# A change to a kernel

A Trainium2 kernel in Tile for eight cores. Each change is traced through the code before it is run; then its result is given, and at the end why.

## The inputs

From the reference program:

~~~python
D_MODEL = 1024
BATCH = 1
SEQ = 512
DEPTH = 1
PLE_DIM = 256
D_CONV = 512
CONV_A_WIDTH = 3
N_HEADS = 4
HEAD_K = 128
HEAD_V = 128
D_DN_K = N_HEADS * HEAD_K
D_DN_V = N_HEADS * HEAD_V
CONV_DN_WIDTH = 3
CHUNK = 64
D_FF = 4 * D_MODEL
EPS = 1e-6
SPLITS = (D_CONV, D_CONV, D_CONV, 2 * D_DN_K + D_DN_V, D_DN_V,
          N_HEADS, N_HEADS, N_HEADS, N_HEADS, D_MODEL, D_MODEL)
D_IN_PROJ = sum(SPLITS)
kernel_name = "hybrid_gated_conv_deltanet_encoder_block"
_drawn_inputs = setup_float32
def setup_float32(seed: int = 0) -> dict:
    key = jax.random.key(0)
    ks = jax.random.split(key, 24)
    L = DEPTH
    f32 = jnp.float32
    def dense(k, fan_in, fan_out):
        return jax.random.normal(k, (L, fan_in, fan_out), f32) * fan_in ** -0.5
    def gain(k, n):
        return 1.0 + 0.02 * jax.random.normal(k, (L, n), f32)
    a_log_f = jnp.log(jax.random.uniform(ks[5], (L, N_HEADS), f32, 1.0, 16.0))
    a_log_b = jnp.log(jax.random.uniform(ks[6], (L, N_HEADS), f32, 1.0, 16.0))
    def dt_bias(k):
        u = jax.random.uniform(k, (L, N_HEADS), f32)
        dt = jnp.exp(u * (jnp.log(0.1) - jnp.log(0.001)) + jnp.log(0.001))
        return dt + jnp.log(-jnp.expm1(-dt))
    return {
        "x": jax.random.normal(ks[0], (BATCH, SEQ, D_MODEL), f32),
        "p": jax.random.normal(ks[1], (DEPTH, BATCH, SEQ, PLE_DIM), f32),
        "g_mix": gain(ks[2], D_MODEL),
        "w_in": dense(ks[3], D_MODEL, D_IN_PROJ),
        "conv_a": jax.random.normal(ks[4], (L, CONV_A_WIDTH, D_CONV), f32) * CONV_A_WIDTH ** -0.5,
        "conv_qkv": jax.random.normal(ks[7], (L, CONV_DN_WIDTH, 2 * D_DN_K + D_DN_V), f32) * CONV_DN_WIDTH ** -0.5,
        "a_log_f": a_log_f,
        "a_log_b": a_log_b,
        "dt_bias_f": dt_bias(ks[8]),
        "dt_bias_b": dt_bias(ks[9]),
        "g_dn_norm": gain(ks[10], HEAD_V),
        "w_a_out": dense(ks[11], D_CONV, D_MODEL),
        "w_dn_out": dense(ks[12], D_DN_V, D_MODEL),
        "w_o": dense(ks[13], D_MODEL, D_MODEL),
        "g_ffn": gain(ks[14], D_MODEL),
        "w_ff1": dense(ks[15], D_MODEL, D_FF),
        "w_ff2": dense(ks[16], D_FF, D_MODEL),
        "g_ple": gain(ks[17], D_MODEL),
        "w_ple_gate": dense(ks[18], D_MODEL, D_MODEL),
        "w_ple_proj": dense(ks[19], PLE_DIM, D_MODEL),
        "g_final": 1.0 + 0.02 * jax.random.normal(ks[20], (D_MODEL,), f32),
    }
def setup_float32(seed=0):
    import zlib
    import numpy as np
    out = dict(_drawn_inputs(seed))
    spreads = {}
    factors = {'g_mix': 2.929,
     'a_log_f': 24.317,
     'g_dn_norm': 35.199,
     'g_ffn': 13.674,
     'g_ple': 200.0,
     'g_final': 25.949,
     'dt_bias_f': 51.32,
     'w_ple_gate': 24.48,
     'p': 8.0,
     'w_ple_proj': 8.0}
    for name, (base, spread) in spreads.items():
        noise = np.random.default_rng([zlib.crc32(name.encode()), seed]).standard_normal(out[name].shape)
        drawn = base * np.exp(spread * noise) if base else spread * noise
        out[name] = __import__('jax').numpy.asarray(drawn.astype(out[name].dtype))
    for name, factor in factors.items():
        out[name] = (out[name] * factor).astype(out[name].dtype)
    return out
def setup_inputs():
    return {k: jnp.asarray(v).astype(jnp.bfloat16) for k, v in setup_float32(0).items()}
~~~

## The kernel

This version passes the check below. Parts that the changes do not touch are left out, as marked.

~~~python
import numpy as np
import ml_dtypes
import concourse.bass as bass
import concourse.tile as tile
from concourse import mybir
BF = mybir.dt.bfloat16
F32 = mybir.dt.float32
F16 = mybir.dt.float16
SYNC = mybir.DependencyInfo(mybir.DependencyClass.Sync, mybir.DependencyReason.DATA)
NOSYNC = mybir.DependencyInfo(mybir.DependencyClass.NoSync, mybir.DependencyReason.DATA)
ACT = mybir.ActivationFunctionType
# ... lines 12 to 17 stand in the diff
        "w_ff1": (None, None, eight),
        "w_ff2": (None, eight, None),
    }
def _tables():
    i = np.arange(128)
    j_, i_ = np.meshgrid(i, i, indexing="ij")
    ident = (j_ == i_).astype(np.float32)
    anti = (j_ + i_ == 127).astype(np.float32)
    incl = (i_ >= j_).astype(np.float32)
    masks = []
    for b in (1, 2, 4, 8, 16, 32, 64):
        same = (j_ // (2 * b)) == (i_ // (2 * b))
        masks.append((same & ((j_ // b) % 2 == 0) & ((i_ // b) % 2 == 1)).astype(np.float32))
    fold = ((j_ % 64) == (i_ % 64)).astype(np.float32)
    low = (j_ > i_).astype(np.float32)
    perms = np.stack([ident, anti], axis=1).astype(ml_dtypes.bfloat16)
    bf = np.stack([incl, low, fold] + masks, axis=1).astype(ml_dtypes.bfloat16)
    return perms, bf
def kernel(tc, ins, outs):
# ... lines 37 to 41 left out
    w_in = ins["w_in"][0].rearrange("(k p) c -> p k c", p=128)
    from contextlib import ExitStack
    with ExitStack() as es:
        sb = es.enter_context(tc.sbuf_pool(name="sb", bufs=1))
        pp = es.enter_context(tc.psum_pool(name="pp", bufs=1))
        def T(name, shape, dt=BF):
            return sb.tile(shape, dt, name=name)
        def TT(name, shape, dt, tag, bufs):
            return sb.tile(shape, dt, name=name, tag=tag, bufs=bufs)
        def PS(shape, dt=F32, tag="ps"):
            return pp.tile(shape, dt, name=tag, tag=tag, bufs={"ps": 4, "pq": 2, "pf": 2}[tag])
# ... lines 53 to 55 left out
        rec_g = T("rec_g", [128, 8, 4, 32])
        rec_o = T("rec_o", [128, 8, 64])
        rec_h = [T(f"rec_h{i}", [128, 8, 2, 64]) for i in range(H_PIECES)]
        rec_f = [T(f"rec_f{i}", [128, 8, len(p), 64]) for i, p in enumerate(F_PIECES)]
# ... lines 60 to 65 left out
        def table(name, after=()):
            p = nc.scalar.preload_act_table_set(name)
            for a in after:
                tc.add_manual_dep(p.ins, a.ins.name, NOSYNC, reason="table order")
            def use(a):
                tc.add_manual_dep(a.ins, p.ins.name, NOSYNC, reason="table order")
                return a
            return use
        with tc.manual_schedule(engines={mybir.EngineType.SP}):
# ... lines 75 to 86 left out
            def keep_warm(n, width):
                for _ in range(n):
                    nc.tensor.matmul(ps_w[:, 0:width], lhsT=warm[:, 0:128], rhs=warm[:, 0:width], start=True, stop=True)
# ... lines 90 to 102 left out
            nc.gpsimd.dma_start(out=rows[40:48, :], in_=ins["g_ple"][0].rearrange("(k c) -> k c", c=128))
            nc.gpsimd.dma_start(out=rows[48:49, :], in_=ins["g_dn_norm"][:, :])
            wq = {}
            w_qkv = TT("w_qkv", [128, 3, 8, 128], BF, "s_q", 1)
            w_bxcz = TT("w_bxcz", [128, 4, 8, 128], BF, "s_b", 1)
            w_ab = T("w_ab", [128, 8, 16])
            cb = T("cb", [128, 10, 128])
            for i, (nm, off) in enumerate((("k", 2048), ("q", 1536), ("v", 2560))):
                wq[nm] = w_qkv[:, i]
                nc.sync.dma_start(out=wq[nm], in_=w_in[:, :, bass.ds(off + hd * 128, 128)])
                if i == 0:
                    nc.sync.dma_start(out=w_ab[:], in_=w_in[:, :, 3584:3600])
                    nc.sync.dma_start(out=cb[:], in_=t_bf[:])
            for i, (nm, off) in enumerate((("b", 0), ("x", 1024), ("c", 512), ("z", 3072))):
                wq[nm] = w_bxcz[:, i]
                nc.sync.dma_start(out=wq[nm], in_=w_in[:, :, bass.ds(off + hd * 128, 128)])
            wg = {}
            w_gate2 = TT("w_gate2", [128, 2, 8, 256], BF, "s_g", 1)
            for i, (nm, off) in enumerate((("ga", 3600), ("gd", 4624))):
                wg[nm] = w_gate2[:, i]
                nc.sync.dma_start(out=wg[nm], in_=w_in[:, :, bass.ds(off + hd * 256, 256)])
            w_a = T("w_a", [128, 4, 1024])
            nc.sync.dma_start(out=w_a[:], in_=ins["w_a_out"][0].rearrange("(k p) c -> p k c", p=128))
            w_d = T("w_d", [128, 4, 1024])
            nc.sync.dma_start(out=w_d[:], in_=ins["w_dn_out"][0].rearrange("(k p) c -> p k c", p=128))
            x_own = T("x_own", [64, 1024])
            p_own = T("p_own", [64, 256])
            for s in range(2):
                st = pid * 32 if s == 0 else 480 - pid * 32
                nc.sync.dma_start(out=x_own[32 * s:32 * s + 32, :], in_=ins["x"][0, bass.ds(st, 32), :])
                nc.sync.dma_start(out=p_own[32 * s:32 * s + 32, :], in_=ins["p"][0, 0, bass.ds(st, 32), :])
            gf = T("gf", [128, 512])
            for s in range(2):
                src = ins["g_final"][512 * s:512 * s + 512]
                nc.sync.dma_start(out=gf[64 * s:64 * s + 64, :], in_=src.unsqueeze(0).to_broadcast([64, 512]))
            w_o = T("w_o", [128, 8, 1024])
            nc.sync.dma_start(out=w_o[:], in_=ins["w_o"][0].rearrange("(k p) c -> p k c", p=128))
        ident = cp[:, 0, :]
        perm = T("perm", [128, 128], F16)
        nc.vector.tensor_copy(perm[:], cp[:, bass.ds(dr, 1), :].rearrange("p o c -> p (o c)"))
        incl, low = cb[:, 0, :], cb[:, 1, :]
# ... lines 144 to 150 stand in the diff
        eps_t = T("eps_t", [128, 1], F32)
        nc.vector.memset(eps_t[:], EPS)
        xT = TT("xT", [128, 8, 512], F16, "s_xT", 1)
# ... lines 154 to 156 left out
        perm_n = T("perm_n", [128, 4, 128], F16)
        ln_exp = []
        def stat(n):
            junk = TT(f"junk{n}", [128, 1024], BF, "f2k", 6)
            if n % 2 == 0:
                nc.scalar.activation(junk[:], x_sb[n], ACT.Square, accum_out=ssq[:, n:n + 1])
# ... lines 163 to 165 left out
        def normalize(hf):
            hs = slice(2 * hf, 2 * hf + 2)
            tab_ln(nc.scalar.activation(lnx[:, hs], ssq[:, hs], ACT.Ln, scale=1.0 / 1024, bias=eps_t[:]))
            ln_exp.append(tab_ln(nc.scalar.activation(rx[:, hs], lnx[:, hs], ACT.Exp, scale=-0.5)))
            for n in (2 * hf, 2 * hf + 1):
                if hf == 0:
                    nc.scalar.activation(perm_n[:, n, :], perm[:], ACT.Copy, scale=rx[:, n:n + 1])
                else:
                    nc.vector.tensor_scalar(out=perm_n[:, n, :], in0=perm[:], scalar1=rx[:, n:n + 1], scalar2=None, op0=ALU.mult)
        def transposes(hf):
            for k in range(8):
                ps = PS([128, 256], tag=("ps", "pf")[k % 2])
                for n in range(2):
                    nc.tensor.matmul(ps[:, 128 * n:128 * n + 128], lhsT=x_sb[2 * hf + n][:, 128 * k:128 * k + 128],
# ... lines 180 to 186 stand in the diff
        ps = PS([128, 36], BF)
        nc.tensor.transpose(ps[:], rows1[:], ident[0:36, 0:36])
        tap2 = T("tap2", [128, 2, 3, 12], F32)
# ... lines 190 to 195 left out
        diag = T("diag", [128, 4, 3, 128], F16)
        for j in range(3):
            nc.vector.tensor_scalar(out=diag[:, 1, j, :], in0=ident, scalar1=taps[:, j, 1:2], scalar2=None, op0=ALU.mult)
        for t in (0, 2):
            for j in range(3):
                nc.gpsimd.tensor_scalar(diag[:, t, j, :], ident, taps[:, j, t:t + 1], None, op0=ALU.mult)
        gm = T("gm", [128, 8], F32)
        ps = PS([128, 8], BF)
        nc.tensor.transpose(ps[:], rows0[:], ident[0:8, 0:8])
        nc.vector.tensor_copy(gm[:], ps[:])
        ps = PS([128, 16])
        nc.tensor.matmul(ps[:], lhsT=ones_b[0:1, :], rhs=sc_row[:], start=True, stop=True)
        sc_all = T("sc_all", [128, 16], F32)
        nc.vector.tensor_copy(sc_all[:], ps[:])
# ... lines 210 to 229 stand in the diff
        nc.gpsimd.tensor_copy(tapa[:, 12:24].rearrange("p (j h) -> p j h", h=4), pc[:, 0:12].rearrange("p (j h) -> p j h", h=4)[:, ::-1, :])
        taps_a = T("taps_a", [128, 3], F32)
# ... lines 232 to 275 stand in the diff
                nc.tensor.matmul(ps_ab[:, n, :], lhsT=xT[:, k, 128 * n:128 * n + 128], rhs=w_ab[:, k, :],
                                 start=(k == 0), stop=(k == 7))
        sp_in = T("sp_in", [128, 2, 4], F32)
        nc.vector.tensor_scalar(out=sp_in[:, 0], in0=ps_ab[:, :, bass.ds(4 * dr + hd + 8, 1)].rearrange("p n o -> p (n o)"),
# ... lines 280 to 285 stand in the diff
        nc.vector.tensor_scalar(out=gpos[:], in0=sp[:, 0:4], scalar1=nega[:], scalar2=6.0e4, op0=ALU.mult, op1=ALU.min)
# ... lines 287 to 305 stand in the diff
        nr2b = T("nr2b", [128, 4], F32)
        NT = T("NT", [128, 4, 128], F16)
        nm_all = TT("nm_all", [128, 7, 4, 128], F16, "big", 1)
        nm = [nm_all[:, l] for l in range(7)]
# ... lines 310 to 344 stand in the diff
                ps = PS([128, 2, 128])
                for n in range(2):
# ... lines 347 to 352 stand in the diff
                    for n in range(2):
                        if g == 0:
                            nc.tensor.matmul(ps[:, n, :], lhsT=ident, rhs=X[g][:, n, :], start=True, stop=False)
                        nc.tensor.matmul(ps[:, n, :], lhsT=P[g][:, n, :], rhs=Y[g][:, n, :], start=(g == 1), stop=True)
                    Xn = TT(f"X{l}{g}", [128, 2, 128], F16, f"X{g}", 2)
                    if g == 0:
                        nc.scalar.activation(Xn[:], ps[:], ACT.Copy)
                    else:
                        nc.vector.tensor_tensor(Xn[:], ps[:], X[g][:], ALU.add)
                    X[g] = Xn
            for g in range(2):
                ps = PS([128, 2, 128])
                for n in range(2):
                    nc.tensor.matmul(ps[:, n, :], lhsT=Y[g][:, n, :], rhs=P[g][:, n, :], start=True, stop=True)
# ... lines 367 to 426 stand in the diff
            nc.tensor.matmul(ps[:], lhsT=P[n // 2][:, n % 2, :], rhs=vk[:, n, :], start=True, stop=True)
            if n % 2 == 0:
# ... lines 429 to 442 stand in the diff
                nc.tensor.matmul(ps[:], lhsT=MT[:, n - 1, :], rhs=S[-1][:], start=False, stop=True)
# ... lines 444 to 454 stand in the diff
            for n in (2 * g, 2 * g + 1):
                s = slice(128 * (n % 2), 128 * (n % 2) + 128)
# ... lines 457 to 490 stand in the diff
        cc.wait_inc(cc.sems[1], inc, acquire=[rec_o[:]])
        tab_ln2 = table("natural_log_exp_and_others", exp_tanh)
# ... lines 493 to 507 stand in the diff
            eng(t[:, :, 32:64], rec_e[:, 1:8:2, m, ::-1])
            return t
        def act_copy(o, i):
            return nc.scalar.activation(o, i, ACT.Copy)
        zg = T("zg", [128, 4, 64])
# ... lines 513 to 522 stand in the diff
            nc.tensor.transpose(ps[:, k, :], p_own[:, 128 * k:128 * k + 128], ident[0:64, 0:64])
        nc.vector.tensor_copy(pT[:], ps[:])
        osq = T("osq", [128, 256])
        nc.scalar.activation(osq[:], os_[:].rearrange("p h c -> p (h c)"), ACT.Square)
        ps = PS([128, 256])
        nc.tensor.matmul(ps[:], lhsT=ones_b[:], rhs=osq[:], start=True, stop=True)
# ... lines 529 to 535 stand in the diff
        nc.vector.tensor_tensor(yd[:], oz[:], ro[:].rearrange("p (h c) -> p h c", h=4), ALU.mult)
        ya = unpack("ya", 0, nc.vector.tensor_copy)
        sg = T("sg", [128, 2, 8, 64])
# ... lines 539 to 549 stand in the diff
            for mm in range(4):
                m = 4 * g + mm
                for k in range(4):
                    nc.tensor.matmul(ps[:, mm, :], lhsT=w_a[:, k, 128 * m:128 * m + 128], rhs=ya[:, k, :], start=(k == 0), stop=(k == 3))
            nc.vector.tensor_tensor(ma[:, 4 * g:4 * g + 4], ps[:], sg[:, 0, 4 * g:4 * g + 4], ALU.mult)
        md = TT("md", [128, 8, 64], F32, "f2k", 6)
        mg = T("mg", [128, 8, 64])
        for g in range(4):
            ps = PS([128, 2, 64])
            gs = slice(2 * g, 2 * g + 2)
# ... lines 560 to 563 left out
            nc.vector.tensor_tensor(md[:, gs], ps[:], sg[:, 1, gs], ALU.mult)
            nc.vector.tensor_tensor(mg[:, gs], md[:, gs], ma[:, gs], ALU.add)
        h1 = T("h1", [128, 8, 64], F32)
        hsq = T("hsq", [128, 8, 2, 64])
        for g in range(H_PIECES):
            gs = slice(2 * g, 2 * g + 2)
            ps = PS([128, 2, 64], tag=("pq", "pf")[g % 2])
            for mm in range(2):
                m = 2 * g + mm
                nc.tensor.matmul(ps[:, mm, :], lhsT=x_own[:, 128 * m:128 * m + 128], rhs=ident[0:64, 0:64], start=True, stop=False)
                for k in range(8):
                    nc.tensor.matmul(ps[:, mm, :], lhsT=w_o[:, k, 128 * m:128 * m + 128], rhs=mg[:, k, :], start=False, stop=(k == 7))
# ... lines 576 to 584 stand in the diff
            nc.tensor.matmul(ps[:, 0:64], lhsT=ones_b[:], rhs=hsq[:, k, 0, :], start=(k == 0), stop=(k == 7))
        for k in range(8):
            nc.tensor.matmul(ps[:, 64:65], lhsT=hsq[:, k].rearrange("p a c -> p (a c)"), rhs=ones_b[:, 0:1], start=(k == 0), stop=(k == 7))
        rh = T("rh", [128, 65], F32)
        nc.vector.tensor_scalar(out=rh[:], in0=ps[:], scalar1=1.0 / 1024, scalar2=EPS, op0=ALU.mult, op1=ALU.add)
        h1r = T("h1r", [128, 8, 64])
        nc.vector.tensor_tensor(h1r[:], h1[:], rh[:, 0:64].unsqueeze(1).to_broadcast([128, 8, 64]), ALU.mult)
        r2c = T("r2c", [128, 1], F32)
        nc.vector.reciprocal(r2c[:], rh[:, 64:65])
        rh4 = T("rh4", [128, 1], F32)
        nc.vector.scalar_tensor_tensor(out=rh4[:], in0=rh[:, 64:65], scalar=4.0 * EPS, in1=rh[:, 64:65], op0=ALU.mult, op1=ALU.mult)
        ps_f = [PS([128, 512], tag="ps") for m in range(4)]
        def ffn1(g):
            for m in range(4):
                for kk in range(2):
                    k = 2 * g + kk
                    nc.tensor.matmul(ps_f[m][:], lhsT=w_1[:, k, 128 * m:128 * m + 128], rhs=rec_h[g][:, :, kk, :],
# ... lines 602 to 604 left out
        w_2 = TT("w_2", [128, 4, 1024], BF, "s_x", 1)
        load_after(w_2, ins["w_ff2"][0], last_h)
        w_gt = []
        for i, tag in enumerate(("s_xT", "s_g")):
            t = TT(f"w_g{i}", [128, 4, 1024], BF, tag, 1)
            load_after(t, ins["w_ple_gate"][0, 512 * i:512 * i + 512], last_h)
            w_gt.append(t)
        fa = TT("fa", [128, 4, 512], BF, "big", 1)
        for m in range(4):
            r = TT(f"fr{m}", [128, 512], F32, "f2k", 6)
# ... lines 615 to 620 left out
            else:
                nc.scalar.activation(fa[:, m, :], r[:], ACT.Square)
# ... lines 623 to 628 left out
        for d, m in order:
# ... lines 630 to 632 left out
            if m == 3:
                i, j = piece_of[d]
                src = psd[d][:].rearrange("p (s c) -> p s c", c=64)
# ... lines 636 to 648 left out
        ps = PS([128, 512], tag="ps")
# ... lines 650 to 665 left out
        def gate(i):
# ... lines 667 to 706 left out
        for c in range(2):
            cs = slice(256 * c, 256 * c + 256)
# ... lines 709 to 716 left out
        ps = PS([128, 2])
# ... lines 718 to 725 left out
        for c in range(2):
            cs = slice(256 * c, 256 * c + 256)
# ... lines 728 to 730 left out
        for c in range(2):
            for h in range(2):
                for s in range(2):
                    col = slice(512 * h + 256 * c, 512 * h + 256 * c + 256)
                    if s == 0:
                        dst = out[0, 0:256, col].rearrange("(R r) c -> r R c", r=32)
                        src = rec_y[c][64 * h:64 * h + 32, :, :]
                    else:
                        dst = out[0, 256:512, col].rearrange("(R r) c -> r R c", r=32)
                        src = rec_y[c][64 * h + 32:64 * h + 64, ::-1, :]
                    (nc.sync, nc.scalar, nc.gpsimd, nc.sync)[2 * h + s].dma_start(out=dst, in_=src)
~~~

## The check

Each version is built for the chip and then run in the instruction-level simulator with its race detector on. The run must end, and the outputs must be finite and agree with the reference within bounds. A version can fail by a data race, a semaphore race, a deadlock, NaN or inf, wrong values, a read of memory that it has not written, or a refusal by the build. The simulator fills memory that was never written with NaN and refuses most reads of bytes that still belong to an earlier tile. Tile gives a tile its slot at its first write; tiles of one tag take their slots in the order in which the code first writes them, while other ready work may be reordered; a deadlock over slots is found when the kernel is built.

## Change 1, to the kernel above

~~~diff
--- before.py
+++ after.py
@@ -12,6 +12,7 @@
 ALU = mybir.AluOpType
 GROUPS = [list(range(8))]
 EPS = 1e-6
+FILL = (500, 900, 260, 700, 500, 450, 250, 400, 300, 300, 300)
 def input_shard_spec():
     eight = ("core_a", "core_b", "hbm")
     return {
@@ -144,7 +145,9 @@
         fold_f = T("fold_f", [128, 128], F32)
         nc.gpsimd.tensor_copy(fold_f[:], cb[:, 2, :])
         ones_b = T("ones_b", [128, 128])
-        nc.gpsimd.memset(ones_b[:], 1.0)
+        nc.vector.memset(ones_b[:], 1.0)
+        one_t = T("one_t", [128, 1], F32)
+        nc.vector.memset(one_t[:], 1.0)
         half = T("half", [128, 8], F32)
         nc.vector.memset(half[:, 0:4], 0.5)
         nc.vector.memset(half[:, 4:8], -0.5)
@@ -180,7 +183,7 @@
                                      rhs=perm_n[:, 2 * hf + n, :], start=True, stop=True)
                 keep_warm(1, 256)
                 dst = xT[:, k, 256 * hf:256 * hf + 256]
-                if k in (1, 4, 7):
+                if k in ((1, 3, 5, 7) if hf == 0 else (1, 3, 5)):
                     ln_exp.append(nc.scalar.activation(dst, ps[:], ACT.Copy, scale=gm[:, k:k + 1]))
                 else:
                     nc.vector.tensor_scalar(out=dst, in0=ps[:], scalar1=gm[:, k:k + 1], scalar2=None, op0=ALU.mult)
@@ -210,20 +213,28 @@
         sc2 = T("sc2", [128, 2], F32)
         nc.vector.tensor_copy(sc2[:], sc_all[:, bass.ds(4 * dr + hd, 2, 8)])
         dtb = sc2[:, 1:2]
-        keep_warm(14, 512)
+        keep_warm(9, 512)
         for n in range(4):
             stat(n)
         normalize(0)
-        transposes(0)
         normalize(1)
         nega = T("nega", [128, 1], F32)
         ln_exp.append(tab_ln(nc.scalar.activation(nega[:], sc2[:, 0:1], ACT.Exp)))
+        pe_order = tc.manual_schedule(engines={mybir.EngineType.PE})
+        pe_order.__enter__()
+        transposes(0)
         transposes(1)
         tab_sp = table("softplus", ln_exp)
+        def split(name, src, n):
+            hi = T(name + "_hi", [128, n])
+            nc.vector.tensor_copy(hi[:], src)
+            lo = T(name + "_lo", [128, n])
+            nc.vector.tensor_tensor(lo[:], src, hi[:], ALU.subtract)
+            return hi, lo
         ps = PS([128, 64], BF, tag="pq")
         nc.tensor.transpose(ps[:], rows[:], ident[0:64, 0:64])
         pc = T("pc", [128, 64], F32)
-        nc.scalar.activation(pc[:], ps[:], ACT.Copy)
+        nc.vector.tensor_copy(pc[:], ps[:])
         g_ffn, g_ple, g_dn = pc[:, 32:40], pc[:, 40:48], pc[:, 48:49]
         tapa = T("tapa", [128, 24], F32)
         nc.gpsimd.tensor_copy(tapa[:, 0:12], pc[:, 0:12])
@@ -232,44 +243,46 @@
         nc.gpsimd.tensor_copy(taps_a[:], tapa[:, bass.ds(dr * 12 + hd, 3, 4)])
         for j in range(3):
             nc.gpsimd.tensor_scalar(diag[:, 3, j, :], ident, taps_a[:, j:j + 1], None, op0=ALU.mult)
-        def split(name, src, n):
-            hi = T(name + "_hi", [128, n])
-            nc.vector.tensor_copy(hi[:], src)
-            lo = T(name + "_lo", [128, n])
-            nc.vector.tensor_tensor(lo[:], src, hi[:], ALU.subtract)
-            return hi, lo
-        def rows_of(ps, parts, rhs):
-            for n in range(4):
-                for i, p in enumerate(parts):
-                    nc.tensor.matmul(ps[:, 128 * n:128 * n + 128], lhsT=p[:, n:n + 1].to_broadcast([128, 128]),
-                                     rhs=rhs, start=(i == 0), stop=(i == len(parts) - 1))
-        def proj(w, lo, hi, tag):
-            ps = PS([128, hi - lo], tag=tag)
-            for k in range(8):
-                nc.tensor.matmul(ps[:], lhsT=w[:, k, :], rhs=xT[:, k, lo:hi], start=(k == 0), stop=(k == 7))
-            return ps
-        act = {}
+        jobs = []
+        def fill(ns):
+            while ns > 0 and jobs:
+                try:
+                    ns -= next(jobs[0])
+                except StopIteration:
+                    jobs.pop(0)
+        def finish(job):
+            while job in jobs:
+                fill(1)
+        def matmuls(shape, tag, calls, done, dt=F32):
+            ps = PS(shape, dt, tag=tag)
+            todo = calls(ps)
+            for i, (cols, kw) in enumerate(todo):
+                nc.tensor.matmul(**kw)
+                if i == len(todo) - 1:
+                    done(ps)
+                yield cols * 0.52
+        def proj(w, lo, hi, tag, done):
+            return matmuls([128, hi - lo], tag, lambda ps: [
+                (hi - lo, dict(out=ps[:], lhsT=w[:, k, :], rhs=xT[:, k, lo:hi], start=(k == 0), stop=(k == 7))) for k in range(8)], done)
+        def run(job):
+            for _ in job:
+                pass
+        act, pre = {}, {}
         exp_tanh = []
-        def qkv(nm, t, tag, halves):
-            pre = T(f"pre_{nm}", [128, 514], F16)
-            nc.gpsimd.memset(pre[:, 0:1], 0.0)
-            nc.gpsimd.memset(pre[:, 513:514], 0.0)
-            o = T(f"act_{nm}", [128, 512], F16)
-            act[nm] = o
-            cuts = ((0, 256), (256, 512)) if halves else ((0, 512),)
-            for lo, hi in cuts:
-                ps = proj(wq[nm], lo, hi, tag)
-                if lo == 0:
-                    nc.scalar.activation(pre[:, 1 + lo:1 + hi], ps[:], ACT.Copy)
-                else:
-                    nc.vector.tensor_copy(pre[:, 1 + lo:1 + hi], ps[:])
-            for lo, hi in cuts:
-                pc2 = PS([128, hi - lo], tag=tag)
-                for j in range(3):
-                    nc.tensor.matmul(pc2[:], lhsT=diag[:, t, j, :], rhs=pre[:, lo + j:hi + j], start=(j == 0), stop=(j == 2))
-                th = TT(f"th_{nm}", [128, hi - lo], F32, "th_k" if halves else "f2k", 2 if halves else 6)
-                exp_tanh.append(tab_exp(nc.scalar.activation(th[:], pc2[:], ACT.Tanh)))
-                nc.vector.scalar_tensor_tensor(out=o[:, lo:hi], in0=th[:], scalar=1.0, in1=pc2[:], op0=ALU.add, op1=ALU.mult)
+        for nm_ in ("k", "q", "v"):
+            pre[nm_] = T(f"pre_{nm_}", [128, 514], F16)
+            nc.gpsimd.memset(pre[nm_][:, 0:1], 0.0)
+            nc.gpsimd.memset(pre[nm_][:, 513:514], 0.0)
+            act[nm_] = T(f"act_{nm_}", [128, 512], F16)
+        kT, qT, vT = act["k"], act["q"], act["v"]
+        def conv_silu(nm, t, lo, hi, tag, name, bufs):
+            def done(ps):
+                th = TT(f"th_{nm}", [128, hi - lo], F32, name, bufs)
+                exp_tanh.append(tab_exp(nc.scalar.activation(th[:], ps[:], ACT.Tanh)))
+                nc.vector.scalar_tensor_tensor(out=act[nm][:, lo:hi], in0=th[:], scalar=1.0, in1=ps[:], op0=ALU.add, op1=ALU.mult)
+            return matmuls([128, hi - lo], tag, lambda ps: [
+                (hi - lo, dict(out=ps[:], lhsT=diag[:, t, j, :], rhs=pre[nm][:, lo + j:hi + j], start=(j == 0), stop=(j == 2))) for j in range(3)], done)
+        run(proj(wq["k"], 0, 256, "ps", lambda ps: nc.vector.tensor_copy(pre["k"][:, 1:257], ps[:])))
         ps_ab = PS([128, 4, 16], tag="pq")
         for n in range(4):
             for k in range(8):
@@ -280,6 +293,7 @@
                                 scalar1=dtb, scalar2=None, op0=ALU.add)
         nc.vector.tensor_scalar(out=sp_in[:, 1], in0=ps_ab[:, :, bass.ds(4 * dr + hd, 1)].rearrange("p n o -> p (n o)"),
                                 scalar1=-1.0, scalar2=None, op0=ALU.mult)
+        tab_sp = table("softplus", ln_exp)
         sp = T("sp", [128, 8], F32)
         tab_exp = table("exp_and_others", [tab_sp(nc.scalar.activation(sp[:], sp_in[:].rearrange("p a n -> p (a n)"), ACT.Softplus))])
         gpos = T("gpos", [128, 4], F32)
@@ -287,19 +301,36 @@
         g_low = T("g_low", [128, 4, 128], F16)
         for n in range(4):
             nc.vector.tensor_scalar(out=g_low[:, n, :], in0=low, scalar1=gpos[:, n:n + 1], scalar2=None, op0=ALU.mult)
+        run(proj(wq["k"], 256, 512, "ps", lambda ps: nc.vector.tensor_copy(pre["k"][:, 257:513], ps[:])))
         g16 = T("g16", [128, 4], F16)
         nc.vector.tensor_copy(g16[:], gpos[:])
         beta = T("beta", [128, 4], F32)
         exp_tanh.append(tab_exp(nc.scalar.activation(beta[:], sp[:, 4:8], ACT.Exp, scale=-1.0)))
         nbeta = T("nbeta", [128, 4], F32)
-        nc.vector.tensor_scalar(out=nbeta[:], in0=beta[:], scalar1=-1.0, scalar2=None, op0=ALU.mult)
+        nc.gpsimd.tensor_scalar(nbeta[:], beta[:], -1.0, None, op0=ALU.mult)
+        def evac(nm):
+            def done(ps):
+                nc.scalar.activation(pre[nm][:, 1:513], ps[:], ACT.Copy)
+            return done
+        jobs.append(proj(wq["q"], 0, 512, "pf", evac("q")))
+        fill(FILL[0])
+        run(conv_silu("k", 1, 0, 256, "ps", "th_k", 2))
+        run(conv_silu("k", 1, 256, 512, "ps", "th_k", 2))
         ps_s = PS([128, 4, 128], tag="pq")
         for n in range(4):
             nc.tensor.matmul(ps_s[:, n, :], lhsT=g_low[:, n, :], rhs=incl, start=True, stop=True)
         e_all = T("e_all", [128, 4, 128], BF)
         exp_tanh.append(tab_exp(nc.scalar.activation(e_all[:], ps_s[:], ACT.Exp, scale=-1.0)))
-        qkv("k", 1, "ps", True)
-        kT = act["k"]
+        ps = PS([128, 12], tag="pq")
+        for c, m in enumerate((incl, ones_b[:], low)):
+            nc.tensor.matmul(ps[:, 4 * c:4 * c + 4], lhsT=m, rhs=g16[:], start=True, stop=True)
+        egc = T("egc", [128, 12], F32)
+        exp_tanh.append(tab_exp(nc.scalar.activation(egc[:], ps[:], ACT.Exp, scale=-1.0)))
+        edec = egc[:, 8:12]
+        jobs.append(proj(wq["v"], 0, 512, "pf", evac("v")))
+        jobs.append(conv_silu("q", 0, 0, 512, "pq", "f2k", 6))
+        jobs.append(conv_silu("v", 2, 0, 512, "pq", "f2k", 6))
+        fill(FILL[1])
         ksq = T("ksq", [128, 512])
         k2 = T("k2", [128, 4], F32)
         r2 = T("r2", [128, 4], F32)
@@ -310,35 +341,131 @@
         P, X = [None, None], [None, None]
         for g in range(2):
             cs = slice(256 * g, 256 * g + 256)
+            nc.scalar.activation(ksq[:, cs], kT[:, cs], ACT.Square)
+        ps_kk = []
+        for g in range(2):
+            ps = PS([128, 2, 128])
+            for n in range(2):
+                s = slice(256 * g + 128 * n, 256 * g + 128 * n + 128)
+                nc.tensor.matmul(ps[:, n, :], lhsT=kT[:, s], rhs=kT[:, s], start=True, stop=True)
+            ps_kk.append(ps)
+            fill(FILL[2])
             ns = slice(2 * g, 2 * g + 2)
-            nc.vector.tensor_tensor(ksq[:, cs], kT[:, cs], kT[:, cs], ALU.mult)
             ps = PS([128, 2])
             for n in range(2):
                 nc.tensor.matmul(ps[:, n:n + 1], lhsT=ksq[:, 256 * g + 128 * n:256 * g + 128 * n + 128], rhs=ones_b[:, 0:1], start=True, stop=True)
             nc.vector.tensor_scalar(out=k2[:, ns], in0=ps[:], scalar1=EPS, scalar2=None, op0=ALU.add)
             nc.vector.reciprocal(r2[:, ns], k2[:, ns])
             nc.vector.tensor_tensor(nr2b[:, ns], r2[:, ns], nbeta[:, ns], ALU.mult)
-            ps = PS([128, 2, 128])
-            for n in range(2):
-                s = slice(256 * g + 128 * n, 256 * g + 128 * n + 128)
-                nc.tensor.matmul(ps[:, n, :], lhsT=kT[:, s], rhs=kT[:, s], start=True, stop=True)
             for n in range(2):
                 m = 2 * g + n
-                nc.vector.scalar_tensor_tensor(out=NT[:, m, :], in0=ps[:, n, :], scalar=nr2b[:, m:m + 1],
+                nc.vector.scalar_tensor_tensor(out=NT[:, m, :], in0=ps_kk[g][:, n, :], scalar=nr2b[:, m:m + 1],
                                                in1=e_all[:, m, :], op0=ALU.mult, op1=ALU.mult)
-            for l in range(4):
+            nc.vector.tensor_tensor(nm[0][:, ns], NT[:, ns], cb[:, 3, :].unsqueeze(1).to_broadcast([128, 2, 128]), ALU.mult)
+            P[g] = TT(f"P0{g}", [128, 2, 128], F16, f"P{g}", 2)
+            nc.vector.tensor_tensor(P[g][:], nm[0][:, ns], ident.unsqueeze(1).to_broadcast([128, 2, 128]), ALU.add)
+            nc.vector.tensor_tensor(nm[1][:, ns], NT[:, ns], cb[:, 4, :].unsqueeze(1).to_broadcast([128, 2, 128]), ALU.mult)
+        for l in (2, 3):
+            for g in range(2):
+                ns = slice(2 * g, 2 * g + 2)
                 nc.vector.tensor_tensor(nm[l][:, ns], NT[:, ns], cb[:, 3 + l, :].unsqueeze(1).to_broadcast([128, 2, 128]), ALU.mult)
-                if l == 0:
-                    P[g] = TT(f"P0{g}", [128, 2, 128], F16, f"P{g}", 2)
-                    nc.vector.tensor_tensor(P[g][:], nm[0][:, ns], ident.unsqueeze(1).to_broadcast([128, 2, 128]), ALU.add)
         for l in range(4, 7):
             nc.gpsimd.tensor_tensor(nm[l], NT[:], cb[:, 3 + l, :].unsqueeze(1).to_broadcast([128, 4, 128]), ALU.mult)
+        kn = T("kn", [128, 4], F32)
+        r2d = T("r2d", [128, 4], F32)
+        e_in = T("e_in", [128, 4, 128])
+        nc.gpsimd.tensor_tensor(r2d[:], r2[:], edec, ALU.mult)
+        nc.gpsimd.tensor_tensor(kn[:], k2[:], half[:, 0:4], ALU.pow)
+        nc.gpsimd.tensor_tensor(e_in[:], e_all[:], incl.unsqueeze(1).to_broadcast([128, 4, 128]), ALU.mult)
+        vk = T("vk", [128, 4, 256])
+        kd = T("kd", [128, 4, 128])
+        aT = T("aT", [128, 4, 128], F16)
+        qt = T("qt", [128, 512])
+        def flip(src, n0, done):
+            return matmuls([128, 2, 128], "pq", lambda ps: [
+                (128, dict(out=ps[:, n, :], lhsT=src[:, 128 * (n0 + n):128 * (n0 + n) + 128], rhs=ident, start=True, stop=True)) for n in range(2)], done)
+        def flip_k(n0):
+            ns = slice(n0, n0 + 2)
+            def done(ps):
+                for n in range(2):
+                    nc.scalar.activation(vk[:, n0 + n, 128:256], ps[:, n, :], ACT.Copy, scale=egc[:, n0 + n:n0 + n + 1])
+                nc.vector.tensor_tensor(kd[:, ns], ps[:], r2d[:, ns].unsqueeze(2).to_broadcast([128, 2, 128]), ALU.mult)
+            return flip(kT, n0, done)
+        def flip_v(n0):
+            ns = slice(n0, n0 + 2)
+            def done(ps):
+                nc.vector.tensor_tensor(vk[:, ns, 0:128], ps[:], kn[:, ns].unsqueeze(2).to_broadcast([128, 2, 128]), ALU.mult)
+            return flip(vT, n0, done)
+        def scores(n0):
+            def done(ps):
+                for n in range(2):
+                    nc.vector.scalar_tensor_tensor(out=aT[:, n0 + n, :], in0=ps[:, n, :], scalar=r2[:, n0 + n:n0 + n + 1],
+                                                   in1=e_in[:, n0 + n, :], op0=ALU.mult, op1=ALU.mult)
+            return matmuls([128, 2, 128], "pq", lambda ps: [
+                (128, dict(out=ps[:, n, :], lhsT=kT[:, 128 * (n0 + n):128 * (n0 + n) + 128], rhs=qT[:, 128 * (n0 + n):128 * (n0 + n) + 128],
+                           start=True, stop=True)) for n in range(2)], done)
+        def rows_calls(parts, rhs):
+            return lambda ps: [(128, dict(out=ps[:, 128 * n:128 * n + 128], lhsT=p[:, n:n + 1].to_broadcast([128, 128]), rhs=rhs,
+                                          start=(i == 0), stop=(i == len(parts) - 1))) for n in range(4) for i, p in enumerate(parts)]
+        def decayed_q(ps):
+            egrow = TT("egrow", [128, 512], F32, "f2k", 6)
+            exp_tanh.append(tab_exp(nc.scalar.activation(egrow[:], ps[:], ACT.Exp, scale=-1.0)))
+            nc.gpsimd.tensor_tensor(qt[:], qT[:], egrow[:], ALU.mult)
+        qsq = T("qsq", [128, 512])
+        rq = T("rq", [128, 4], F32)
+        rq_row = T("rq_row", [128, 512], F32)
+        def q_norm(ps):
+            q2 = T("q2", [128, 4], F32)
+            nc.vector.tensor_scalar(out=q2[:], in0=ps[:], scalar1=EPS, scalar2=128.0, op0=ALU.add, op1=ALU.mult)
+            nc.gpsimd.tensor_tensor(rq[:], q2[:], half[:, 4:8], ALU.pow)
+        def q_squares():
+            nc.scalar.activation(qsq[:], qT[:], ACT.Square)
+            yield 0
+        def q_row():
+            yield from matmuls([128, 512], "pq", rows_calls(split("rq", rq[:], 4), ident),
+                               lambda ps: nc.scalar.activation(rq_row[:], ps[:], ACT.Copy))
+        snd_e = T("snd_e", [128, 8, 2, 32])
+        def slot(m):
+            return snd_e[:, :, m, :]
+        def v32(ap):
+            return ap.rearrange("p (j c) -> p j c", c=32)
+        def TE(name, n, dt=F32):
+            return TT(name, [128, n], dt, "te", 5)
+        bsb = TE("bsb", 257)
+        csb = TE("csb", 256)
+        bx = T("bx", [128, 258])
+        nc.gpsimd.memset(bx[:, 0:1], 0.0)
+        def z_done(ps):
+            zt = TE("zt", 256)
+            exp_tanh.append(tab_exp(nc.scalar.activation(zt[:], ps[:], ACT.Tanh, scale=0.5)))
+            nc.vector.scalar_tensor_tensor(out=slot(1), in0=v32(zt[:]), scalar=1.0, in1=v32(ps[:]), op0=ALU.add, op1=ALU.mult)
+        chunks_ready = flip_v(2)
+        q_ready = matmuls([128, 512], "pq", rows_calls((g16,), incl), decayed_q)
+        jobs += [
+            flip_k(0), flip_k(2),
+            proj(wq["b"], 0, 257, "pf", lambda ps: nc.scalar.activation(bsb[:], ps[:], ACT.Copy)),
+            flip_v(0), chunks_ready,
+            q_squares(),
+            proj(wq["x"], 0, 257, "pf", lambda ps: nc.vector.tensor_tensor(bx[:, 1:258], ps[:], bsb[:], ALU.mult)),
+            scores(0), scores(2),
+            matmuls([128, 4], "pq", lambda ps: [(64, dict(out=ps[:, n:n + 1], lhsT=qsq[:, 128 * n:128 * n + 128], rhs=ones_b[:, 0:1],
+                                                          start=True, stop=True)) for n in range(4)], q_norm),
+            q_ready,
+            proj(wq["c"], 0, 256, "pf", lambda ps: nc.scalar.activation(csb[:], ps[:], ACT.Copy)),
+            proj(wq["z"], 0, 256, "pf", z_done),
+            matmuls([128, 256], "pq", lambda ps: [(256, dict(out=ps[:], lhsT=diag[:, 3, j, :], rhs=bx[:, j:j + 256],
+                                                             start=(j == 0), stop=(j == 2))) for j in range(3)],
+                    lambda ps: nc.vector.tensor_tensor(slot(0), v32(ps[:]), v32(csb[:]), ALU.mult)),
+            q_row(),
+        ]
+        fill(FILL[3])
         for g in range(2):
             ps = PS([128, 2, 128])
             for n in range(2):
                 nc.tensor.matmul(ps[:, n, :], lhsT=P[g][:, n, :], rhs=ident, start=True, stop=True)
             X[g] = TT(f"X0{g}", [128, 2, 128], F16, f"X{g}", 2)
             nc.scalar.activation(X[g][:], ps[:], ACT.Copy)
+        fill(FILL[4])
         for l in range(1, 7):
             Y = [None, None]
             for g in range(2):
@@ -347,6 +474,7 @@
                     nc.tensor.matmul(ps[:, n, :], lhsT=nm[l][:, 2 * g + n, :], rhs=X[g][:, n, :], start=True, stop=True)
                 Y[g] = TT(f"Y{l}{g}", [128, 2, 128], F16, f"Y{g}", 2)
                 nc.scalar.activation(Y[g][:], ps[:], ACT.Copy)
+            fill(FILL[5])
             if l < 6:
                 for g in range(2):
                     ps = PS([128, 2, 128])
@@ -367,60 +495,8 @@
                 Pn = TT(f"P{l}{g}", [128, 2, 128], F16, f"P{g}", 2)
                 nc.vector.tensor_tensor(Pn[:], ps[:], P[g][:], ALU.add)
                 P[g] = Pn
-        ps = PS([128, 12], tag="pq")
-        for c, m in enumerate((incl, ones_b[:], low)):
-            nc.tensor.matmul(ps[:, 4 * c:4 * c + 4], lhsT=m, rhs=g16[:], start=True, stop=True)
-        egc = T("egc", [128, 12], F32)
-        exp_tanh.append(tab_exp(nc.scalar.activation(egc[:], ps[:], ACT.Exp, scale=-1.0)))
-        edec = egc[:, 8:12]
-        r2d = T("r2d", [128, 4], F32)
-        nc.gpsimd.tensor_tensor(r2d[:], r2[:], edec, ALU.mult)
-        kn = T("kn", [128, 4], F32)
-        nc.gpsimd.tensor_tensor(kn[:], k2[:], half[:, 0:4], ALU.pow)
-        qkv("v", 2, "pq", False)
-        vT = act["v"]
-        vk = T("vk", [128, 4, 256])
-        kd = T("kd", [128, 4, 128])
-        ps = PS([128, 4, 128], tag="pq")
-        for n in range(4):
-            nc.tensor.matmul(ps[:, n, :], lhsT=vT[:, 128 * n:128 * n + 128], rhs=ident, start=True, stop=True)
-        nc.vector.tensor_tensor(vk[:, :, 0:128], ps[:], kn[:].unsqueeze(2).to_broadcast([128, 4, 128]), ALU.mult)
-        ps = PS([128, 4, 128], tag="pq")
-        for n in range(4):
-            nc.tensor.matmul(ps[:, n, :], lhsT=kT[:, 128 * n:128 * n + 128], rhs=ident, start=True, stop=True)
-        nc.vector.tensor_tensor(vk[:, :, 128:256], ps[:], egc[:, 0:4].unsqueeze(2).to_broadcast([128, 4, 128]), ALU.mult)
-        nc.vector.tensor_tensor(kd[:], ps[:], r2d[:].unsqueeze(2).to_broadcast([128, 4, 128]), ALU.mult)
-        qkv("q", 0, "pf", False)
-        qT = act["q"]
-        e_in = T("e_in", [128, 4, 128])
-        nc.gpsimd.tensor_tensor(e_in[:], e_all[:], incl.unsqueeze(1).to_broadcast([128, 4, 128]), ALU.mult)
-        ps = PS([128, 512], tag="pq")
-        for n in range(4):
-            s = slice(128 * n, 128 * n + 128)
-            nc.tensor.matmul(ps[:, s], lhsT=kT[:, s], rhs=qT[:, s], start=True, stop=True)
-        aT = T("aT", [128, 4, 128], F16)
-        for n in range(4):
-            nc.vector.scalar_tensor_tensor(out=aT[:, n, :], in0=ps[:, 128 * n:128 * n + 128], scalar=r2[:, n:n + 1],
-                                           in1=e_in[:, n, :], op0=ALU.mult, op1=ALU.mult)
-        ps = PS([128, 512], tag="pq")
-        rows_of(ps, (g16,), incl)
-        egrow = TT("egrow", [128, 512], F32, "f2k", 6)
-        exp_tanh.append(tab_exp(nc.scalar.activation(egrow[:], ps[:], ACT.Exp, scale=-1.0)))
-        qt = T("qt", [128, 512])
-        nc.gpsimd.tensor_tensor(qt[:], qT[:], egrow[:], ALU.mult)
-        qsq = T("qsq", [128, 512])
-        nc.vector.tensor_tensor(qsq[:], qT[:], qT[:], ALU.mult)
-        ps = PS([128, 4], tag="pq")
-        for n in range(4):
-            nc.tensor.matmul(ps[:, n:n + 1], lhsT=qsq[:, 128 * n:128 * n + 128], rhs=ones_b[:, 0:1], start=True, stop=True)
-        q2 = T("q2", [128, 4], F32)
-        nc.vector.tensor_scalar(out=q2[:], in0=ps[:], scalar1=EPS, scalar2=128.0, op0=ALU.add, op1=ALU.mult)
-        rq = T("rq", [128, 4], F32)
-        nc.gpsimd.tensor_tensor(rq[:], q2[:], half[:, 4:8], ALU.pow)
-        ps = PS([128, 512], tag="pq")
-        rows_of(ps, split("rq", rq[:], 4), ident)
-        rq_row = TT("rq_row", [128, 512], F32, "f2k", 6)
-        nc.scalar.activation(rq_row[:], ps[:], ACT.Copy)
+            fill(FILL[6])
+        finish(chunks_ready)
         UW = T("UW", [128, 4, 256])
         for n in range(4):
             ps = PS([128, 256])
@@ -429,14 +505,10 @@
                 nc.scalar.activation(UW[:, n, :], ps[:], ACT.Copy, scale=beta[:, n:n + 1])
             else:
                 nc.vector.tensor_scalar(out=UW[:, n, :], in0=ps[:], scalar1=beta[:, n:n + 1], scalar2=None, op0=ALU.mult)
+        fill(FILL[7])
         MT = T("MT", [128, 2, 128])
-        for n in (1, 2):
-            ps = PS([128, 128])
-            nc.tensor.matmul(ps[:], lhsT=UW[:, n, 128:256], rhs=kd[:, n, :], start=True, stop=True)
-            nc.vector.scalar_tensor_tensor(out=MT[:, n - 1, :], in0=ident, scalar=egc[:, 4 + n:5 + n], in1=ps[:],
-                                           op0=ALU.mult, op1=ALU.subtract)
         S = []
-        for n in range(3):
+        def state(n):
             ps = PS([128, 128])
             nc.tensor.matmul(ps[:], lhsT=kd[:, n, :], rhs=UW[:, n, 0:128], start=True, stop=(n == 0))
             if n:
@@ -444,11 +516,23 @@
             s_ = T(f"S{n}", [128, 128])
             exp_tanh.append(nc.scalar.activation(s_[:], ps[:], ACT.Copy))
             S.append(s_)
-        ps = PS([128, 3, 128], tag="pq")
+        state(0)
+        for n in (1, 2):
+            ps = PS([128, 128])
+            nc.tensor.matmul(ps[:], lhsT=UW[:, n, 128:256], rhs=kd[:, n, :], start=True, stop=True)
+            nc.vector.scalar_tensor_tensor(out=MT[:, n - 1, :], in0=ident, scalar=egc[:, 4 + n:5 + n], in1=ps[:],
+                                           op0=ALU.mult, op1=ALU.subtract)
+        fill(FILL[8])
+        finish(q_ready)
+        ps = PS([128, 3, 128])
         for n in (1, 2, 3):
             nc.tensor.matmul(ps[:, n - 1, :], lhsT=UW[:, n, 128:256], rhs=aT[:, n, :], start=True, stop=True)
         qe = T("qe", [128, 3, 128])
         nc.vector.tensor_tensor(qe[:], qt[:, 128:512].rearrange("p (n c) -> p n c", c=128), ps[:], ALU.subtract)
+        state(1)
+        fill(FILL[9])
+        state(2)
+        fill(FILL[10])
         snd_o = T("snd_o", [128, 8, 64])
         for g in range(2):
             ps_o = PS([128, 256])
@@ -457,34 +541,11 @@
                 nc.tensor.matmul(ps_o[:, s], lhsT=UW[:, n, 0:128], rhs=aT[:, n, :], start=True, stop=(n == 0))
                 if n:
                     nc.tensor.matmul(ps_o[:, s], lhsT=S[n - 1][:], rhs=qe[:, n - 1, :], start=False, stop=True)
+            if g == 0:
+                fill(1.0e6)
             dst = snd_o[:, :, 0:32] if g == 0 else snd_o[:, ::-1, 32:64]
             nc.vector.tensor_tensor(dst, ps_o[:].rearrange("p (j c) -> p j c", c=32),
                                     rq_row[:, 256 * g:256 * g + 256].rearrange("p (j c) -> p j c", c=32), ALU.mult)
-        snd_e = T("snd_e", [128, 8, 2, 32])
-        def slot(m):
-            return snd_e[:, :, m, :]
-        def v32(ap):
-            return ap.rearrange("p (j c) -> p j c", c=32)
-        def TE(name, n, dt=F32):
-            return TT(name, [128, n], dt, "te", 5)
-        ps_b = proj(wq["b"], 0, 257, "pf")
-        bsb = TE("bsb", 257)
-        nc.scalar.activation(bsb[:], ps_b[:], ACT.Copy)
-        ps_x = proj(wq["x"], 0, 257, "pf")
-        bx = T("bx", [128, 258])
-        nc.gpsimd.memset(bx[:, 0:1], 0.0)
-        nc.vector.tensor_tensor(bx[:, 1:258], ps_x[:], bsb[:], ALU.mult)
-        ps_c = proj(wq["c"], 0, 256, "pf")
-        csb = TE("csb", 256)
-        nc.scalar.activation(csb[:], ps_c[:], ACT.Copy)
-        ps = PS([128, 256], tag="pf")
-        for j in range(3):
-            nc.tensor.matmul(ps[:], lhsT=diag[:, 3, j, :], rhs=bx[:, j:j + 256], start=(j == 0), stop=(j == 2))
-        nc.vector.tensor_tensor(slot(0), v32(ps[:]), v32(csb[:]), ALU.mult)
-        ps_z = proj(wq["z"], 0, 256, "pf")
-        zt = TE("zt", 256)
-        exp_tanh.append(tab_exp(nc.scalar.activation(zt[:], ps_z[:], ACT.Tanh, scale=0.5)))
-        nc.vector.scalar_tensor_tensor(out=slot(1), in0=v32(zt[:]), scalar=1.0, in1=v32(ps_z[:]), op0=ALU.add, op1=ALU.mult)
         inc = cc.remote_dma_broadcast_einops(rec_e[:], snd_e[:], remote_sem=cc.sems[0], rearrange="R p S m c -> S p R m c")
         cc.wait_inc(cc.sems[0], inc, acquire=[rec_e[:]])
         inc = cc.remote_dma_broadcast_einops(rec_o[:], snd_o[:], remote_sem=cc.sems[1], rearrange="R p S c -> S p R c")
@@ -493,15 +554,18 @@
         snd_g = T("snd_g", [128, 8, 4, 32])
         gate_exp = []
         for i, (nm_, c) in enumerate((("ga", 0), ("ga", 1), ("gd", 0), ("gd", 1))):
-            ps = proj(wg[nm_][:, :, 128 * c:128 * c + 128], 0, 256, "pf")
-            ge = TE(f"ge{i}", 256)
-            gate_exp.append(tab_ln2(nc.scalar.activation(ge[:], ps[:], ACT.Exp, scale=-1.0)))
-            gq = TE(f"gq{i}", 256)
-            nc.vector.tensor_scalar(out=gq[:], in0=ge[:], scalar1=1.0e30, scalar2=1.0, op0=ALU.min, op1=ALU.add)
-            with nc.allow_low_precision(reason="a gate in (0, 1), rounded once"):
-                nc.vector.reciprocal(snd_g[:, :, i, :], v32(gq[:]))
+            def gate_done(ps):
+                gv = TE(f"gv{i}", 256)
+                nc.vector.tensor_scalar(out=gv[:], in0=ps[:], scalar1=-80.0, scalar2=None, op0=ALU.max)
+                gu = TE(f"gu{i}", 256)
+                tab_ln2(nc.scalar.activation(gu[:], gv[:], ACT.Exp, scale=-1.0))
+                gl = TE(f"gl{i}", 256)
+                tab_ln2(nc.scalar.activation(gl[:], gu[:], ACT.Ln, bias=one_t[:]))
+                gate_exp.append(tab_ln2(nc.scalar.activation(snd_g[:, :, i, :], v32(gl[:]), ACT.Exp, scale=-1.0)))
+            run(proj(wg[nm_][:, :, 128 * c:128 * c + 128], 0, 256, "pf", gate_done))
         inc = cc.remote_dma_broadcast_einops(rec_g[:], snd_g[:], remote_sem=cc.sems[2], rearrange="R p S m c -> S p R m c")
         cc.wait_inc(cc.sems[2], inc, acquire=[rec_g[:]])
+        pe_order.__exit__(None, None, None)
         def unpack(name, m, eng):
             t = T(name, [128, 4, 64])
             eng(t[:, :, 0:32], rec_e[:, 0:8:2, m, :])
@@ -513,10 +577,14 @@
         nc.vector.tensor_scalar(out=zg[:, :, 0:32], in0=rec_e[:, 0:8:2, 1, :], scalar1=g_dn, scalar2=0.5, op0=ALU.mult, op1=ALU.mult)
         nc.vector.tensor_scalar(out=zg[:, :, 32:64], in0=rec_e[:, 1:8:2, 1, ::-1], scalar1=g_dn, scalar2=0.5, op0=ALU.mult, op1=ALU.mult)
         os_ = T("os_", [128, 4, 64], F32)
-        nc.vector.tensor_tensor(os_[:], rec_o[:, 0:8:2, :], rec_o[:, 1:8:2, ::-1], ALU.add)
+        got_o = nc.vector.tensor_tensor(os_[:], rec_o[:, 0:8:2, :], rec_o[:, 1:8:2, ::-1], ALU.add)
         def load_after(tile_, src, dep):
             d = nc.sync.dma_start(out=tile_[:], in_=src.rearrange("(k p) c -> p k c", p=128))
             tc.add_manual_dep(d.ins, dep.ins.name, SYNC, reason="keep the queues free for the exchange")
+        w_1 = TT("w_1", [128, 8, 512], BF, "s_b", 1)
+        load_after(w_1, ins["w_ff1"][0], got_o)
+        w_p = TT("w_p", [128, 2, 1024], BF, "s_q", 1)
+        load_after(w_p, ins["w_ple_proj"][0], got_o)
         pT = T("pT", [128, 2, 64])
         ps = PS([128, 2, 64], BF, tag="pf")
         for k in range(2):
@@ -529,7 +597,7 @@
         lno = TT("lno", [128, 256], F32, "te", 5)
         tab_ln2(nc.scalar.activation(lno[:], ps[:], ACT.Ln, scale=1.0 / 128, bias=eps_t[:]))
         ro = TT("ro", [128, 256], F32, "te", 5)
-        tab_th = table("exp_and_others", gate_exp + [tab_ln2(nc.scalar.activation(ro[:], lno[:], ACT.Exp, scale=-0.5))])
+        gate_exp.append(tab_ln2(nc.scalar.activation(ro[:], lno[:], ACT.Exp, scale=-0.5)))
         oz = TT("oz", [128, 4, 64], F32, "te", 5)
         nc.vector.tensor_tensor(oz[:], os_[:], zg[:], ALU.mult)
         yd = T("yd", [128, 4, 64])
@@ -539,11 +607,7 @@
         for a in range(2):
             for c in range(2):
                 nc.gpsimd.tensor_copy(sg[:, a, c:8:2, 0:32], rec_g[:, 0:8:2, 2 * a + c, :])
-                got_g = act_copy(sg[:, a, c:8:2, 32:64], rec_g[:, 1:8:2, 2 * a + c, ::-1])
-        w_1 = TT("w_1", [128, 8, 512], BF, "s_b", 1)
-        load_after(w_1, ins["w_ff1"][0], got_g)
-        w_p = TT("w_p", [128, 2, 1024], BF, "s_q", 1)
-        load_after(w_p, ins["w_ple_proj"][0], got_g)
+                act_copy(sg[:, a, c:8:2, 32:64], rec_g[:, 1:8:2, 2 * a + c, ::-1])
         ma = TT("ma", [128, 8, 64], F32, "f2k", 6)
         for g in range(2):
             ps = PS([128, 4, 64], tag="pf")
@@ -576,9 +640,10 @@
             s = T(f"snd_h{g}", [128, 2, 64])
             last_h = nc.vector.tensor_tensor(s[:], ps[:], g_ffn[:, gs].unsqueeze(2).to_broadcast([128, 2, 64]), ALU.mult)
             nc.scalar.activation(h1[:, gs, :], ps[:], ACT.Copy)
-            nc.scalar.activation(hsq[:, gs], ps[:].unsqueeze(2).to_broadcast([128, 2, 2, 64]), ACT.Square)
+            gate_exp.append(nc.scalar.activation(hsq[:, gs], ps[:].unsqueeze(2).to_broadcast([128, 2, 2, 64]), ACT.Square))
             inc = cc.remote_dma_broadcast_einops(rec_h[g][:], s[:], remote_sem=sem_h[g], repeat="R p k c -> S p R k c")
             cc.wait_inc(sem_h[g], inc, acquire=[rec_h[g][:]])
+        tab_th = table("exp_and_others", gate_exp)
         es.enter_context(tc.manual_schedule(engines={mybir.EngineType.PE}))
         ps = PS([128, 65], tag="pf")
         for k in range(8):
~~~

### Trace

1. Hunks in order.
   - `FILL` gains 11 numbers. `ones_b` is now set on VectorE, and `one_t` [128,1] F32 is new.
   - `transposes` evacuates k = 1,3,5,7 or 1,3,5 on ScalarE.
   - The warm-up drops to 9. `normalize(1)` and `nega` precede `transposes(0)`. A PE manual schedule opens. `split` moves up, and `pc` is copied by VectorE.
   - `jobs`, `fill`, `finish`, `matmuls`, `proj`, `conv_silu` replace `qkv` and `rows_of`. Tags are ps (4), pq (2), pf (2).
   - A second `tab_sp` appears, `nbeta` moves to GpSimd, and `egc` is computed earlier.
   - The g loop splits into `ps_kk` and the norms. The flips, scores, q norm and b/x/c/z become jobs.
   - State and MT are reordered, and the jobs are emptied inside the output loop.
   - The gates become exp, ln, exp over tag te. The loads of `w_1` and `w_p` depend on `got_o`. `tab_th` moves below the h loop.

2. Can the job queue lose or misorder a matmul? `fill` calls `next(jobs[0])` and pops only at `StopIteration`. `matmuls` creates its PSUM tile at the first `next`, issues one matmul per step, and calls `done(ps)` after the last one, before its yield. In `finish`, `while job in jobs: fill(1)` compares generator objects, and every matmul step costs more than 0. `q_squares` yields 0, so the loop simply proceeds. Python scope: the lambdas bind parameters or comprehension variables; `gate_done` reads the loop's `i`, but `run` finishes it in the same trip. The parameter `nm` hides the later mask list. Nothing is lost.

3. Trips of the queue. `FILL[0]` = 500 and a 512-column step costs 266.24, so two matmuls of the q projection run, one pf tile open. `FILL[1]` = 900 runs four more. The two `FILL[2]` = 260 calls run one each, which completes q's eight. `FILL[3]` = 700 runs three of v, `FILL[4]` two, and the first `FILL[5]` = 500 two. Then `FILL[6]` = 250 gives the eighth. Only afterwards does conv q open a pq tile. The direct pq users `ps_ab`, `ps_s` and the [128,12] tile all come before any pq job. At the end `fill(1.0e6)` runs the rest with g == 0.

4. Can in-order PE with PSUM slots close a cycle? A slot wait is harmful if a tile's reader depends on the new tile's matmul or on PE work behind it. For pq and pf, each job's readers are emitted at its last matmul, and only one job is open at a time; two slots suffice. For ps, the g loop opens kk0, norm0, kk1, norm1: four tiles, with kk0's readers emitted inside trip 0. The l loop opens two Y tiles, two X tiles and two P tiles, each with a reader emitted directly after it. In the output loop `ps_o` waits across the fill, but those jobs use only pq and pf. The readers' other operands (`kn`, `r2d`, `e_in`, `egc`) are emitted before the jobs that use them. No cycle is found.

5. Who writes before each moved read?
   - Conv k's first half reads `pre["k"]` columns 0 to 257. Column 257 comes from the second projection (257:513), run before both convs; columns 0 and 513 are memset.
   - UW reads `vk`, and MT and state read `kd`. `finish(chunks_ready)` covers flip_k(0), flip_k(2), flip_v(0), flip_v(2), queued in that order after conv v.
   - `qe` reads `aT` and `qt`. `finish(q_ready)` covers both scores and `decayed_q`.
   - `rq_row` is written by the last job, before `snd_o` for g = 0. `split` inside `q_row` runs after `q_norm`, because a generator body starts only when it is reached.
   - `bx` has column 0 memset and 1:258 written; the last tap reads 2:258. `csb` precedes its use. `snd_e` has both slots filled before its broadcast.

6. Does state still recur correctly? `state(0)` precedes MT. `state(1)` uses MT[:,0] and S[0]; `state(2)` uses MT[:,1] and S[1]. The output trips use S[0] to S[2] with qe[0] to qe[2]. The arithmetic is unchanged.

7. Does interleaving damage an accumulation? By the Trainium skill's PSUM page, a first matmul clears bits across its whole bank and quadrants. The interleaved job tiles have other tags, hence other banks. Inside one tile the groups run in sequence: `rows_calls` issues hi then lo for each n, and X issues ident then P·Y. A later start cannot disturb a finished sum, since only bits are cleared. This closes.

8. Do two engines meet in a bank? `flip_k` has ScalarE read `ps` twice and VectorE read the same tile; `conv_silu` has Tanh then VectorE. The skill's PSUM page calls simultaneous reads of one bank and quadrant a collision, but Tile serialises any same-bank pair of engines within a tensor. GpSimd's moved operands (`nbeta`, `r2d`, `kn`, `e_in`, `qt`) are all SBUF. Each VectorE instruction has at most one PSUM tensor input.

9. Are activation tables safe? The first `tab_sp` preload has predecessors `ln_exp` but no user, since the name is rebound. Could it land after the exp preload? The second preload has the same predecessors and comes later in the code, so the first is ready no later and has the earlier place. It is then merely redundant. No line forces that order, so a small doubt stays. Every Exp and Tanh of a job is appended to `exp_tanh` before `tab_ln2`. `tab_th` waits for `gate_exp`, which now holds the gates, `ro` and the Squares; Tanh's remaining uses lie after it.

10. Do the new gates stay finite and right? exp(−ln(1+exp(−v))) equals the sigmoid. The clamp at −80 bounds exp at 5.5e34, inside fp32. For large v the result is exp(0) = 1. With g_mix near 2.9, pre-activations reach some tens at most. The bias `one_t` is a written [128,1] F32. Dropping the reciprocal also drops its low-precision permission; the activation writes BF16 as others here do.

11. Slots of SBUF tags. te has 5: bsb, csb, zt, then gv, gu, gl four times, then lno, ro, oz, first written in code order, with each reader soon after. f2k receives th_q, th_v, egrow; `rq_row` left for its own 2 KiB. Growth is about 2 KiB, and the total cannot be formed. `w_1` takes s_b after all b/x/c/z projections were emitted, and `w_p` takes s_q after q/k/v; `got_o` exists before both loads.

12. Exchange: the three broadcasts keep their semaphores 0, 1, 2 and their waits. No increment or clear is added. `pe_order.__exit__` precedes the second PE schedule.

13. Weighing: no certain fault stands. The riskiest new access is `UW` reading `vk`, filled by queued jobs, and `finish(chunks_ready)` closes it. The remaining doubts are the unused softplus preload, the `out=` keyword and the unseen space total. The forecast is a pass.

Verdict before the run: it passes the check (chance of passing: 80 in 100).

### Result

The version passed the check.

## Why change 1 passed

A near version read memory that it had not written, or went out of bounds:

~~~text
concourse.bass_interp.WorkerFailure: Worker process crashed during simulation: 1 (exit code 1), 2 (exit code 1), 3 (exit code 1), 4 (exit code 1), 5 (exit code 1), 6 (exit code 1), 7 (exit code 1), 8 (exit code 1)
Worker 1 raised RuntimeError: Attempt to read data for sbuf tensor vk_524 (id: 91) accessed memory that's partially uninitialized
(The other workers' errors are in this exception's `raised`, and on stderr.)
~~~

From that version to this one:

~~~diff
--- before.py
+++ after.py
@@ -251,4 +251,7 @@
                 except StopIteration:
                     jobs.pop(0)
+        def finish(job):
+            while job in jobs:
+                fill(1)
         def matmuls(shape, tag, calls, done, dt=F32):
             ps = PS(shape, dt, tag=tag)
@@ -437,14 +440,16 @@
             exp_tanh.append(tab_exp(nc.scalar.activation(zt[:], ps[:], ACT.Tanh, scale=0.5)))
             nc.vector.scalar_tensor_tensor(out=slot(1), in0=v32(zt[:]), scalar=1.0, in1=v32(ps[:]), op0=ALU.add, op1=ALU.mult)
+        chunks_ready = flip_v(2)
+        q_ready = matmuls([128, 512], "pq", rows_calls((g16,), incl), decayed_q)
         jobs += [
             flip_k(0), flip_k(2),
             proj(wq["b"], 0, 257, "pf", lambda ps: nc.scalar.activation(bsb[:], ps[:], ACT.Copy)),
+            flip_v(0), chunks_ready,
             q_squares(),
+            proj(wq["x"], 0, 257, "pf", lambda ps: nc.vector.tensor_tensor(bx[:, 1:258], ps[:], bsb[:], ALU.mult)),
             scores(0), scores(2),
-            proj(wq["x"], 0, 257, "pf", lambda ps: nc.vector.tensor_tensor(bx[:, 1:258], ps[:], bsb[:], ALU.mult)),
-            flip_v(0), flip_v(2),
             matmuls([128, 4], "pq", lambda ps: [(64, dict(out=ps[:, n:n + 1], lhsT=qsq[:, 128 * n:128 * n + 128], rhs=ones_b[:, 0:1],
                                                           start=True, stop=True)) for n in range(4)], q_norm),
-            matmuls([128, 512], "pq", rows_calls((g16,), incl), decayed_q),
+            q_ready,
             proj(wq["c"], 0, 256, "pf", lambda ps: nc.scalar.activation(csb[:], ps[:], ACT.Copy)),
             proj(wq["z"], 0, 256, "pf", z_done),
@@ -492,4 +497,5 @@
                 P[g] = Pn
             fill(FILL[6])
+        finish(chunks_ready)
         UW = T("UW", [128, 4, 256])
         for n in range(4):
@@ -518,4 +524,5 @@
                                            op0=ALU.mult, op1=ALU.subtract)
         fill(FILL[8])
+        finish(q_ready)
         ps = PS([128, 3, 128])
         for n in (1, 2, 3):
~~~

The easiest place to break is the first `UW` matmul, which reads `vk[:, n, :]`. Its left half is written only by the `done` of `flip_v(0)` and `flip_v(2)`, queued jobs that the `fill` budgets may not reach. The near version queued these after `scores` and the x projection.

Counted with `FILL` (no differing line changes it), its last `fill(FILL[6])` leaves x at six of eight matmuls. No `flip_v` has started, so `UW` reads an unwritten half. That ties to the message: `vk_524` "partially uninitialized". The rule comes from the code and the message: a read must follow its write in emission.

Here the flips stand before x. `flip_v(2)` then issues its last matmul in `fill(FILL[6])` at l = 5. `finish(chunks_ready)` guarantees this for any budgets, but emits nothing at these values.

`finish(q_ready)` does work. After `fill(FILL[8])`, `q_ready` has issued one of its four matmuls; the call emits the other three and `decayed_q`, which writes `qt` before `qe` reads it. Without it the near version would likely have met a second such read (not run).

On a chip. No chip run of this version is shown, and a pass in the simulator leaves that open.

The trace in hindsight. Step 5 decided it, naming both guarded reads. Step 3 is false in "the first `FILL[5]` = 500 two": `FILL[5]` is 450. Two matmuls still run, so its count stands. Step 13's "`finish(chunks_ready)` closes it" is incomplete: at these budgets the new job order has already emitted `flip_v(2)`, and the call is the guarantee. Step 5's claim for `q_ready` holds, with three matmuls still pending there. The pass settles the open doubts for the check: the unused softplus preload, the `out=` keyword and the space total. Step 11's space total rested on left-out lines; step 9's preload order was a guess.

To carry over. When work moves into a queue drained by cost budgets, count how far each `fill` gets before every consumer, and check that a forced drain stands before each read outside the queue whose writer is queued.
